# A change to a kernel

A Trainium2 kernel in raw Bass. Each change is traced through the code before it is run; then its result is given, and at the end why.

## The inputs

From the reference program:

~~~python
D_MODEL = 2048
BATCH = 1
SEQ = 256
DEPTH = 2
N_MIXERS = 3
EPS = 1e-6
SB_HEADS = 16
SB_HEAD_DIM = D_MODEL // SB_HEADS
SB_BLOCK = 128
GM_WIDTH = D_MODEL
GM_GROUPS = 16
GM_GROUP_DIM = GM_WIDTH // GM_GROUPS
GM_CHUNK = 128
RET_HEADS = 8
RET_QK_DIM = D_MODEL // RET_HEADS
RET_V_DIM = 2 * D_MODEL // RET_HEADS
RET_CHUNK = 128
ROPE_BASE = 10000.0
D_FF = -(-8 * D_MODEL // (3 * 256)) * 256
kernel_name = "hybrid_sb_gmlp_retention_trunk"
_drawn_inputs = setup_inputs
def setup_inputs(seed: int = 0) -> dict:
    key = jax.random.key(seed)
    ks = jax.random.split(key, 20)
    D, f32 = D_MODEL, jnp.float32
    n_sb = len(range(0, DEPTH, N_MIXERS))
    n_gm = len(range(1, DEPTH, N_MIXERS))
    n_ret = len(range(2, DEPTH, N_MIXERS))
    def w(k, shape, fan_in):
        return jax.random.normal(k, shape, f32) * (fan_in ** -0.5)
    def gain(k, shape):
        return 1.0 + 0.02 * jax.random.normal(k, shape, f32)
    return {
        "x": jax.random.normal(ks[0], (BATCH, SEQ, D), f32),
        "sb_norm": gain(ks[1], (n_sb, D)),
        "sb_w_qkv": w(ks[2], (n_sb, D, 3 * D), D),
        "sb_w_o": w(ks[3], (n_sb, D, D), D),
        "gm_norm": gain(ks[4], (n_gm, D)),
        "gm_w_in": w(ks[5], (n_gm, D, 2 * GM_WIDTH), D),
        "gm_v_norm": gain(ks[6], (n_gm, GM_WIDTH)),
        "gm_w_s": w(ks[7], (n_gm, GM_GROUPS, GM_CHUNK, GM_CHUNK), GM_CHUNK),
        "gm_b_s": 1.0 + 0.1 * jax.random.normal(ks[8], (n_gm, GM_GROUPS, GM_CHUNK), f32),
        "gm_w_o": w(ks[9], (n_gm, GM_WIDTH, D), GM_WIDTH),
        "ret_norm": gain(ks[10], (n_ret, D)),
        "ret_w_qkvg": w(ks[11], (n_ret, D, 6 * D), D),
        "ret_gn": gain(ks[12], (n_ret, 2 * D)),
        "ret_w_o": w(ks[13], (n_ret, 2 * D, D), 2 * D),
        "ffn_norm": gain(ks[14], (DEPTH, D)),
        "ffn_w_gate_up": w(ks[15], (DEPTH, D, 2 * D_FF), D),
        "ffn_w_down": w(ks[16], (DEPTH, D_FF, D), D_FF),
        "final_norm": gain(ks[17], (D,)),
    }
def setup_inputs(seed=0):
    import zlib
    import numpy as np
    out = dict(_drawn_inputs(seed))
    spreads = {}
    factors = {'sb_norm': 3.363,
     'gm_norm': 4.231,
     'gm_v_norm': 24.365,
     'ffn_norm': 3.083,
     'final_norm': 7.972,
     'gm_b_s': 2.741}
    for name, (base, spread) in spreads.items():
        noise = np.random.default_rng([zlib.crc32(name.encode()), seed]).standard_normal(out[name].shape)
        drawn = base * np.exp(spread * noise) if base else spread * noise
        out[name] = __import__('jax').numpy.asarray(drawn.astype(out[name].dtype))
    for name, factor in factors.items():
        out[name] = (out[name] * factor).astype(out[name].dtype)
    return out
~~~

## The kernel

This version passes the check below. Parts that the changes do not touch are left out, as marked.

~~~python
import concourse.bass as bass
from concourse import mybir
from contextlib import ExitStack
def hybrid_trunk(nc, x, sb_norm, sb_w_qkv, sb_w_o, gm_norm, gm_w_in, gm_v_norm, gm_w_s, gm_b_s, gm_w_o,
                 ffn_norm, ffn_w_gate_up, ffn_w_down, final_norm, out):
    f32 = mybir.dt.float32
    f32r = mybir.dt.float32r
    bf16 = mybir.dt.bfloat16
    ALU = mybir.AluOpType
    ACT = mybir.ActivationFunctionType
    AX = mybir.AxisListType
    P = 128
    Q = 32
    S, D = x.shape
    RT = S // P
    F = ffn_w_down.shape[1]
    CH = 512
    KD = D // P
    KF = F // P
    ND = D // CH
    NF = F // CH
    TC = CH // P
    A = (D - CH) // 2
    HEADS, DH = 16, D // 16
    HG = TC
    EPS = 1e-6
    SB_SCALE = float(DH) ** -0.5
    RING = 4
    LEAD = 3
    KP = 2
    PD = KD // KP
    PF = KF // KP
    assert PD % RING == 0 and 2 * PF % RING == 0
    AT_QKV = 0
    AT_SBO = AT_QKV + 3 * ND * PD
    AT_UP = [AT_SBO + ND * PD, 0]
    AT_DOWN = [AT_UP[0] + 2 * NF * PD, 0]
    AT_GMI = AT_DOWN[0] + ND * PF
    AT_GMO = AT_GMI + 2 * ND * PD
    AT_UP[1] = AT_GMO + ND * PD
    AT_DOWN[1] = AT_UP[1] + 2 * NF * PD
    PIECES = AT_DOWN[1] + ND * PF
    LATE = PD - TC // KP
    QK_FIRST = {15: (0, (0, 1)), 16: (0, (2, 3)), 17: (0, (4, 5)), 18: (0, (6, 7)), 19: (1, (0, 1)), 20: (1, (2,)),
                21: (1, (3, 4)), 22: (1, (5, 6)), 23: (1, (7,))}
    QK_ROUND = {PD * (1 + second) + 1 + n: (second, units) for second in range(2)
                for n, units in enumerate(((0, 1), (2,), (3,), (4,), (5,), (6,), (7,)))}
    PAIR = [(c, p) for ps in (range(LATE), range(LATE, PD)) for c in range(2) for p in ps]
    FIRST = PAIR + [(2, p) for p in range(PD)]
    SBO_PAIR = [(c, p) for c in range(2) for p in range(LATE)] + [(c, p) for p in range(LATE, PD) for c in range(2)]
    def half(v):
        return v % 2
    ctx = ExitStack()
    with ctx:
        def sb(name, shape, dt=f32):
            return ctx.enter_context(nc.sbuf_tensor(name, shape, dt))
        def sem(name):
            return ctx.enter_context(nc.semaphore(name))
        h = sb("h", [P, RT, D])
        xT = sb("xT", [P, KD, 2, S], f32r)
        xT_hi, xT_lo = xT[:, :, 0], xT[:, :, 1]
        raw = sb("raw", [P, RING, KP, CH])
        w_hi = sb("w_hi", [P, RING, KP, CH], f32r)
        w_lo = sb("w_lo", [P, RING, KP, CH], f32r)
# ... lines 65 to 85 left out
        HB = KF * S * 4
        def at(name, offset, shape, dt=f32):
            return nc.alloc_sbuf_tensor_at(name, shape, dt, offset=R0 + offset)
# ... lines 89 to 91 left out
        FREE = KD * S * 4
        CB = RT * CH * 4
# ... lines 94 to 98 left out
        ZW = 3 * P
        ZB = ZW * 4
# ... lines 101 to 113 left out
        acc = ctx.enter_context(nc.psum_tensor("acc", [P, 2 * RT * CH], f32))
        tp = [ctx.enter_context(nc.psum_tensor(f"tp{i}", [P, TC * S], f32)) for i in range(2)]
        raw_loaded = [sem(f"raw_loaded{i}") for i in range(RING)]
        hi_ready, lo_ready, used = sem("hi_ready"), sem("lo_ready"), sem("used")
# ... lines 118 to 120 left out
        x_loaded = [sem(f"x_loaded{c}") for c in range(ND)]
        x0_rest_loaded, w0_half_loaded = sem("x0_rest_loaded"), sem("w0_half_loaded")
        half_hi, half_lo, warm_filled = sem("half_hi"), sem("half_lo"), sem("warm_filled")
        n_turned = [sem(f"n{m}_turned") for m in range(4)]
        n_hi = [sem(f"n{m}_hi") for m in range(4)]
        n_lo = [sem(f"n{m}_lo") for m in range(4)]
# ... lines 127 to 150 left out
        rstd_r = [sem("rstd_r0"), sem("rstd_r1")]
        out_r0, out_act, out_dve, stored = sem("out_r0"), sem("out_act"), sem("out_dve"), sem("stored")
        block = ctx.enter_context(nc.Block())
        def fills(base, it, per, p):
            return base // RING + it * (per // RING) + p // RING + 1
        def acc_at(chunk, rt):
            return acc[:, bass.ds(half(chunk) * (RT * CH) + rt * CH, CH)]
        def acc_both(chunk):
            return acc[:, bass.ds(half(chunk) * (RT * CH), RT * CH)].rearrange("p (r n) -> p r n", r=RT)
        def tile(t, k):
            return t[:, bass.ds(k, 1), :].rearrange("p k t -> p (k t)")
        @block.sync
        def _(sp):
            def load_x(cs, done):
                sp.dma_start(h[:, :, cs], x[:, cs].rearrange("(r p) n -> p r n", p=P)).then_inc(done, 16)
            def load(base, it, per, p, src, k0):
                if not (base == 0 and isinstance(it, int) and it == 0 and p < RING):
                    sp.wait_ge(lo_ready, base + it * per + p - RING + 1)
                sp.dma_start(raw[:, p % RING], src[:, k0:k0 + KP, :]).then_inc(raw_loaded[p % RING], 16)
            qkv = sb_w_qkv[0].rearrange("(k p) n -> p k n", p=P)
            def first_round():
                for t, (sec, p) in enumerate(FIRST):
                    src = qkv[:, :, sec * D:sec * D + CH]
                    if t == 0:
                        sp.dma_start(raw[:, 0, 0:KP // 2], src[:, 0:KP // 2, :]).then_inc(w0_half_loaded, 16)
                        load_x(slice(0, CH // 2), x_loaded[0])
                        sp.dma_start(raw[:, 0, KP // 2:KP], src[:, KP // 2:KP, :]).then_inc(raw_loaded[0], 16)
                        load_x(slice(CH // 2, CH), x0_rest_loaded)
                        continue
                    if t in (2, 3, 5):
                        c = {2: 1, 3: 2, 5: 3}[t]
                        load_x(slice(c * CH, (c + 1) * CH), x_loaded[c])
                    load(AT_QKV, 0, 3 * PD, t, src, p * KP)
            def qkv_body(j):
                for sec in range(3):
                    src = qkv[:, :, bass.ds(j * CH + sec * D, CH)]
                    for p in range(PD):
                        load(AT_QKV, j, 3 * PD, sec * PD + p, src, p * KP)
            def square(base, w, first=0):
                src = w.rearrange("(k p) n -> p k n", p=P)
                with sp.Fori(first, w.shape[1] // CH) as c:
                    for p in range(PD):
                        load(base, c, PD, p, src[:, :, bass.ds(c * CH, CH)], p * KP)
# ... lines 194 to 232 left out
        def _(pool):
            for t, v in ((ident[:, :], 0.0), (below[:, :], 1.0), (upto[:, :], 1.0), (stop[:, :], 1.0),
                         (minus_half[:, :], -0.5), (left[:, ZW:ZW + 2], 1.0), (probT[:, :], 0.0)):
                nc.gpsimd.memset(t, v).then_inc(consts_filled, 1)
            pool.wait_ge(consts_filled, 7)
            def select(t, op, fill, base, pattern, mul):
                return nc.gpsimd.affine_select(out=t, in_=t, compare_op=op, fill=fill, base=base, pattern=pattern,
                                               channel_multiplier=mul)
            select(ident[:, :], ALU.not_equal, 1.0, 0, [[-1, P]], 1).then_inc(consts_ready, 1)
            select(below[:, :], ALU.is_gt, 0.0, 0, [[-1, P]], 1).then_inc(consts_ready, 1)
            select(upto[:, :], ALU.is_ge, 0.0, 0, [[1, P]], -1).then_inc(consts_ready, 1)
            select(stop[:, 0:P], ALU.is_ge, 0.0, 0, [[1, P]], -1).then_inc(consts_ready, 1)
            select(stop[:, P:3 * P], ALU.is_ge, 0.0, -P, [[1, 2 * P]], -1).then_inc(consts_ready, 1)
            for m, src in enumerate((ffn_norm[0], gm_norm[0], ffn_norm[1])):
                nc.gpsimd.dma_start(rows[m * KD:(m + 1) * KD, :],
                                    src.rearrange("(k p) -> k p", p=P)).then_inc(rows_loaded, 16)
            nc.gpsimd.dma_start(rows[3 * KD:4 * KD, :], gm_b_s[0]).then_inc(rows_loaded, 16)
            def power(m):
                pool.wait_ge(n_total[m], 1)
                nc.gpsimd.tensor_tensor(out=rstd[:, m, :], in0=total[:, m, :], in1=minus_half[:, :],
                                        op=ALU.pow).then_inc(n_rstd[m], 1)
            power(0)
            nc.gpsimd.dma_start(gain_bc[:, :], gm_v_norm[0:1, :].to_broadcast([P, D])).then_inc(vgain_loaded, 16)
            power(1)
            pool.wait_ge(used, AT_GMI)
            nc.gpsimd.dma_start(ws_raw[:, :, :], gm_w_s[0].rearrange("g t s -> t g s")).then_inc(ws_loaded, 16)
            power(2)
            power(5)
            pool.wait_ge(vn_ready, RT)
            nc.gpsimd.dma_start(gain_bc[:, :], final_norm[0:1, :].to_broadcast([P, D])).then_inc(fgain_loaded, 16)
            power(3)
            for r in range(RT):
                pool.wait_ge(total_r[r], 1)
                nc.gpsimd.tensor_tensor(out=rstd[:, 4, r:r + 1], in0=total[:, 4, r:r + 1],
                                        in1=minus_half[:, r:r + 1], op=ALU.pow).then_inc(rstd_r[r], 1)
        @block.scalar
        def _(act):
            act.dma_start(rows_first[:, :], sb_norm[0].rearrange("(k p) -> k p", p=P)).then_inc(first_loaded, 16)
            def split(base, it, per, p):
                act.wait_ge(raw_loaded[p % RING], 16 * fills(base, it, per, p))
                if not (base == 0 and isinstance(it, int) and it == 0 and p < RING):
                    act.wait_ge(used, base + it * per + p - RING + 1)
                nc.scalar.activation(w_hi[:, p % RING], raw[:, p % RING], ACT.Copy).then_inc(hi_ready, 1)
            def ahead(base, it, per, p):
                if not (base == AT_DOWN[1] and isinstance(it, int) and base + it * per + p + LEAD >= PIECES):
                    split(base, it, per, p + LEAD)
            def turned_gained(m, c, seen):
                act.wait_ge(n_turned[m], seen)
                for k in range(TC):
                    last = nc.scalar.activation(tile(xT_hi, c * TC + k),
                                                tp[0 if m or half(c) == 0 else 1][:, k * S:(k + 1) * S], ACT.Copy,
                                                scale=cols[:, bass.ds(c * TC + (m * KD + k), 1)])
                last.then_inc(n_hi[m], 1)
            def x_tiles_gained(ks, seen):
                act.wait_ge(n_turned[0], seen)
                for k in ks:
                    nc.scalar.activation(tile(xT_hi, k), tp[half(k // TC)][:, (k % TC) * S:(k % TC + 1) * S], ACT.Copy,
                                         scale=cols[:, k:k + 1]).then_inc(n_hi[0], 1)
            def split_half(p, n, done):
                ks = slice(n * KP // 2, (n + 1) * KP // 2)
                nc.scalar.activation(w_hi[:, p, ks], raw[:, p, ks], ACT.Copy).then_inc(done, 1)
            def squares(m, c, src):
                for r in range(RT):
                    last = nc.scalar.activation(junk[:, r], src[:, r], ACT.Square,
                                                accum_out=sumsq[:, m, r, bass.ds(c, 1)])
                last.then_inc(n_sq[m], 1)
            def carry(which, m, c):
                act.wait_ge(res_ready[which], c + 1)
                nc.scalar.activation(h[:, :, bass.ds(c * CH, CH)], res[:, :, :], ACT.Copy)
                squares(m, c, res)
            def norm_chunk(which, m, c):
                carry(which, m, c)
                turned_gained(m, c, c + 1)
            def q_or_k(j, sec, dst, done, t_end):
                act.wait_ge(used, AT_QKV + j * (3 * PD) + t_end)
                if not isinstance(j, int):
                    act.wait_ge(qk_turned, j * 2 - 1 + sec)
                for r in range(RT):
                    last = nc.scalar.activation(dst[:, r], acc_at(j * 3 + sec, r), ACT.Copy, scale=rstd[:, 0, r:r + 1])
                last.then_inc(done, 1)
            def qkT_copy(g, second):
                act.wait_ge(qk_turned, g * 2 + (1 + second))
                nc.scalar.activation((kT if second else qT)[:, :, :], (k_t if second else q_t)[:, :, :],
                                     ACT.Copy).then_inc(qkT_ready, 1)
            def v_scaled(j):
                act.wait_ge(used, AT_QKV + j * (3 * PD) + 3 * PD)
                for r in range(RT):
                    last = nc.scalar.activation(v_f[:, r], acc_at(j * 3 + 2, r), ACT.Copy, scale=rstd[:, 0, r:r + 1])
                last.then_inc(v_out, 1)
            def sigmoids(g, i):
                act.wait_ge(z_ready, g * HG + (i + 1))
                nc.scalar.activation(keep[:, :], tp[0][:, 0:ZW], ACT.Sigmoid, scale=-SB_SCALE)
                nc.scalar.activation(take[:, :], tp[0][:, 0:ZW], ACT.Sigmoid, scale=SB_SCALE).then_inc(sig_ready, 1)
            def probT_copy(g, i):
                act.wait_ge(pT_turned, i + 1)
                nc.scalar.activation(probT[:, :], tp[0][:, CH:CH + ZW], ACT.Copy).then_inc(pT_ready, 1)
            def probT_blocks(g, i, sources):
                if 0 in sources:
# ... lines 331 to 341 left out
            def o_high(g, i):
                act.wait_ge(o_ready, g * HG + (i + 1))
                nc.scalar.activation(tile(hid_hi, g * HG + i), tp[1][:, (i % 2) * CH:(i % 2) * CH + S],
                                     ACT.Copy).then_inc(o_hi, 1)
            def attention(g, t):
                if t == 1:
# ... lines 348 to 354 left out
                    if t == 9 + 4 * i:
                        o_high(g, i)
                    if t in (6 + 4 * i, 7 + 4 * i):
                        probT_blocks(g, i, ((0, 1), (2, 3))[t - 6 - 4 * i])
            act.wait_ge(w0_half_loaded, 16)
            split_half(0, 0, half_hi)
            act.wait_ge(rows_turned, 1)
            nc.scalar.activation(cols[:, 0:KD], tp[1][:, 0:KD], ACT.Copy).then_inc(cols_ready, 1)
            act.wait_ge(cols_ready, 1)
            x_tiles_gained((0, 1), 1)
            act.wait_ge(raw_loaded[0], 16)
            split_half(0, 1, hi_ready)
            x_tiles_gained((2, 3), 2)
            act.wait_ge(raw_loaded[1], 16)
            split_half(1, 0, half_hi)
            split_half(1, 1, hi_ready)
            x_tiles_gained((4, 5), 3)
            split(AT_QKV, 0, 3 * PD, 2)
            x_tiles_gained((6, 7), 3)
            def qkv_round(j, with_attention):
                for t in range(3 * PD):
                    if not with_attention and t == 1:
                        x_tiles_gained(range(2 * TC, 3 * TC), 4)
                    ahead(AT_QKV, j, 3 * PD, t)
                    if not with_attention:
                        if t == 8:
                            x_tiles_gained(range(3 * TC, 4 * TC), 5)
                        if 3 <= t < 3 + ND:
                            c = t - 3
                            if c:
                                act.wait_ge(n_sq[0], c)
                            if c == ND - 1:
                                act.wait_ge(x_loaded[c], 16)
                            squares(0, c, h[:, :, c * CH:(c + 1) * CH])
                        if t == 6:
                            act.wait_ge(rows_turned, 2)
                            nc.scalar.activation(cols[:, KD:5 * KD], tp[0][:, 0:4 * KD],
                                                 ACT.Copy).then_inc(cols_ready, 1)
                    if t == (PD - 1 if with_attention else PD + LATE - 1):
                        if not with_attention:
                            act.wait_ge(n_rstd[0], 1)
                        q_or_k(j, 0, q_s, q_out, t + 1)
                    if t == 2 * PD - 1:
                        q_or_k(j, 1, k_s, k_out, 2 * PD)
                    if t == 3 * PD - 1:
                        v_scaled(j)
                    if with_attention:
                        attention(j - 1, t)
# ... lines 403 to 406 left out
            for s in range(2 * PD):
# ... lines 408 to 419 left out
                if s == 2 * PD - 1:
                    norm_chunk(0, 1, 0)
            def residual_rest(which, m, base, first):
                with act.Fori(first, ND) as c:
                    for p in range(PD):
                        ahead(base, c, PD, p)
                        if p == 1:
                            carry(which, m, c - 1)
                        if p == 6:
                            turned_gained(m, c - 1, c)
            residual_rest(0, 1, AT_SBO, 2)
            def gate_silu(layer, i, pieces=PD):
                act.wait_ge(used, AT_UP[layer] + pieces + i * (2 * PD))
                for r in range(RT):
                    last = nc.scalar.activation(gate[:, r], acc_at(0, r), ACT.Silu,
                                                scale=rstd[:, 1 + 2 * layer, r:r + 1])
                last.then_inc(gate_ready[layer], 1)
            def hidden_high(layer, i):
                act.wait_ge(f_turned[layer], i + 1)
                nc.scalar.activation(hid_hi[:, bass.ds(i * TC, TC), :],
                                     tp[1][:, :].rearrange("p (k t) -> p k t", k=TC), ACT.Copy).then_inc(f_hi[layer], 1)
# ... lines 441 to 470 left out
            def gelu(c, dst, pieces=PD):
                act.wait_ge(used, AT_GMI + pieces + c * PD)
                for r in range(RT):
                    last = nc.scalar.activation(dst[r], acc_at(c, r), ACT.Gelu_apprx_tanh, scale=rstd[:, 2, r:r + 1])
                last.then_inc(gelu_ready, 1)
# ... lines 476 to 491 left out
            def y_high(c):
                act.wait_ge(y_turned, c + 1)
                nc.scalar.activation(hid_hi[:, bass.ds(c * TC, TC), :],
                                     tp[0][:, :].rearrange("p (k t) -> p k t", k=TC), ACT.Copy).then_inc(y_hi, 1)
            def u_chunk(c, carried):
                for p in range(PD):
                    ahead(AT_GMI + ND * PD, c, PD, p)
                    if p == 6 and carried:
                        y_high(c - 1)
                    if p == PD - 1:
                        gelu(c + ND, [u_s[:, r] for r in range(RT)])
# ... lines 503 to 511 left out
            def mean_squares(r, c):
                return nc.scalar.activation(junk[:, r], h[:, r, c * CH:(c + 1) * CH], ACT.Square, scale=float(D) ** -0.5,
                                            accum_out=sumsq[:, 4, r, c:c + 1])
            def final_squares(c):
                act.wait_ge(res_ready[3], c + 1)
                for r in range(RT):
                    last = mean_squares(r, c)
                last.then_inc(n_sq[4], 1)
# ... lines 520 to 531 left out
            act.wait_ge(rstd_r[1], 1)
            nc.scalar.activation(h[:, 1, A:D - CH], h[:, 1, A:D - CH], ACT.Copy, scale=rstd[:, 4, 1:2]).then_inc(out_act, 1)
            act.wait_ge(out_act, 1)
            act.dma_start(out.rearrange("(r p) n -> p r n", p=P)[:, 1, A:D - CH], h[:, 1, A:D - CH]).then_inc(stored, 16)
        @block.vector
        def _(dve):
            def split(base, it, per, p):
                dve.wait_ge(hi_ready, base + it * per + p + 1)
                nc.vector.tensor_tensor(w_lo[:, p % RING], raw[:, p % RING], w_hi[:, p % RING].bitcast(f32),
                                        ALU.subtract).then_inc(lo_ready, 1)
            def ahead(base, it, per, p):
                if not (base == AT_DOWN[1] and isinstance(it, int) and base + it * per + p + LEAD >= PIECES):
                    split(base, it, per, p + LEAD)
            def gained_low(m, c, seen):
                dve.wait_ge(n_hi[m], seen)
                for k in range(TC):
                    last = nc.vector.scalar_tensor_tensor(
                        out=tile(xT_lo, c * TC + k), in0=tp[0 if m or half(c) == 0 else 1][:, k * S:(k + 1) * S],
                        scalar=cols[:, bass.ds(c * TC + (m * KD + k), 1)], in1=tile(xT_hi, c * TC + k).bitcast(f32),
                        op0=ALU.mult, op1=ALU.subtract)
                last.then_inc(n_lo[m], 1)
            def x_tiles_low(ks):
                for k in ks:
                    dve.wait_ge(n_hi[0], k // 2 * 2 + 2)
                    nc.vector.scalar_tensor_tensor(
                        out=tile(xT_lo, k), in0=tp[half(k // TC)][:, (k % TC) * S:(k % TC + 1) * S],
                        scalar=cols[:, k:k + 1], in1=tile(xT_hi, k).bitcast(f32), op0=ALU.mult,
                        op1=ALU.subtract).then_inc(n_lo[0], 1)
            def split_half(p, n, ready, seen, done):
                ks = slice(n * KP // 2, (n + 1) * KP // 2)
                dve.wait_ge(ready, seen)
                nc.vector.tensor_tensor(w_lo[:, p, ks], raw[:, p, ks], w_hi[:, p, ks].bitcast(f32),
                                        ALU.subtract).then_inc(done, 1)
            def turn_res(p, ready, seen, done):
                units = ((0, 1), (2,), (3,), (4,), (5,), (6, 7))[p] if p < 6 else ()
                if p == 0:
                    dve.wait_ge(ready, seen)
                for n in units:
                    for b in (2 * (n % 2), 2 * (n % 2) + 1):
                        a = n // 2
                        last = nc.vector.transpose(
                            tp[0][b * Q:(b + 1) * Q, :].rearrange("p (k r q t) -> p k r q t", k=TC, r=RT, q=4)[:, :, :, a],
                            res[a * Q:(a + 1) * Q, :, :].rearrange("p r (k q c) -> p k r q c", k=TC, q=4)[:, :, :, b])
                if p == 5:
                    last.then_inc(done, 1)
            def mean_square(m, seen):
                dve.wait_ge(n_sq[m], seen)
                nc.vector.tensor_reduce(out=total[:, m, :], in_=sumsq[:, m], op=ALU.add, axis=AX.X).then_inc(n_step[m], 1)
                dve.wait_ge(n_step[m], 1)
                nc.vector.tensor_scalar(total[:, m, :], total[:, m, :], 1.0 / D, EPS, ALU.mult,
                                        ALU.add).then_inc(n_total[m], 1)
            def add_residual(which, chunk, seen, dst):
                dve.wait_ge(used, seen)
                nc.vector.tensor_tensor(dst, acc_both(chunk), h[:, :, bass.ds(chunk * CH, CH)],
                                        ALU.add).then_inc(res_ready[which], 1)
            def turn_x(c, units):
                if 0 in units:
                    dve.wait_ge(x_loaded[c], 16)
                    dve.wait_ge(n_lo[0], TC * (c - 1))
                for n in units:
                    for b in (2 * (n % 2), 2 * (n % 2) + 1):
                        a = n // 2
                        last = nc.vector.transpose(
                            tp[c % 2][b * Q:(b + 1) * Q, :].rearrange("p (k r q t) -> p k r q t", k=TC, r=RT,
                                                                       q=4)[:, :, :, a],
                            h[a * Q:(a + 1) * Q, :, c * CH:(c + 1) * CH].rearrange("p r (k q c) -> p k r q c", k=TC,
                                                                                   q=4)[:, :, :, b])
                if 7 in units:
                    last.then_inc(n_turned[0], 1)
# ... lines 601 to 624 left out
            def turn_blocks(g, i):
                dve.wait_ge(prob_ready, g * HG + (i + 1))
                if i:
                    dve.wait_ge(pT_ready, g * HG + i)
                nc.vector.transpose(prob_blk[:, :], prob[:, :]).then_inc(blocks_turned, 1)
            def o_low(g, i):
                dve.wait_ge(o_hi, g * HG + (i + 1))
                nc.vector.tensor_tensor(tile(hid_lo, g * HG + i), tp[1][:, (i % 2) * CH:(i % 2) * CH + S],
                                        tile(hid_hi, g * HG + i).bitcast(f32), ALU.subtract).then_inc(o_lo, 1)
            def attention(g, t):
                for i in range(HG):
                    if t == 5 + 4 * i:
                        break_stick(g, i)
                        turn_blocks(g, i)
                for i in range(HG):
                    if t == 9 + 4 * i:
                        o_low(g, i)
            nc.vector.memset(junk[:, :, :], 0.0).then_inc(warm_filled, 1)
            split_half(0, 0, half_hi, 1, half_lo)
            dve.wait_ge(cols_ready, 1)
            x_tiles_low((0, 1))
            split_half(0, 1, hi_ready, 1, lo_ready)
            x_tiles_low((2, 3))
            split_half(1, 0, half_hi, 2, half_lo)
            split_half(1, 1, hi_ready, 2, lo_ready)
            x_tiles_low((4, 5))
            split(AT_QKV, 0, 3 * PD, 2)
            x_tiles_low((6, 7))
            dve.wait_ge(consts_ready, 5)
            def qkv_round(j, with_attention):
                for t in range(3 * PD):
                    if t == 1 and not with_attention:
                        x_tiles_low(range(2 * TC, 3 * TC))
                    ahead(AT_QKV, j, 3 * PD, t)
                    if not with_attention:
                        if 2 <= t < 8:
                            turn_x(3, ((0, 1), (2,), (3,), (4,), (5,), (6, 7))[t - 2])
                        if t == 7:
                            mean_square(0, ND)
                        if t == 9:
                            x_tiles_low(range(3 * TC, 4 * TC))
                    if with_attention:
                        attention(j - 1, t)
                    qk = QK_ROUND if with_attention else QK_FIRST
                    if t in qk:
                        turn_qk(j, *qk[t])
# ... lines 671 to 674 left out
            for s in range(2 * PD):
# ... lines 676 to 684 left out
                if s == 2 * PD - 1:
                    gained_low(1, 0, 1)
                    dve.wait_ge(n_sq[1], 1)
                    add_residual(0, 1, AT_SBO + 2 * PD, res[:, :, :])
            def residual_rest(which, m, base, first):
                with dve.Fori(first, ND) as c:
                    for p in range(PD):
                        ahead(base, c, PD, p)
                        turn_res(p, res_ready[which], c, n_turned[m])
                        if p == 7:
                            gained_low(m, c - 1, c)
                        if p == PD - 1:
                            dve.wait_ge(n_sq[m], c)
                            add_residual(which, c, base + PD + c * PD, res[:, :, :])
            residual_rest(0, 1, AT_SBO, 2)
            def up_out(layer, i):
                dve.wait_ge(used, AT_UP[layer] + 2 * PD + i * (2 * PD))
                dve.wait_ge(gate_ready[layer], i + 1)
                for r in range(RT):
                    last = nc.vector.scalar_tensor_tensor(
                        out=res[:, r], in0=acc_at(1, r), scalar=rstd[:, 1 + 2 * layer, r:r + 1], in1=gate[:, r],
                        op0=ALU.mult, op1=ALU.mult)
                last.then_inc(f_res[layer], 1)
            def turn_hidden(layer, i, n):
                if n == 0:
                    dve.wait_ge(f_res[layer], i + 1)
                for b in (2 * (n % 2), 2 * (n % 2) + 1):
                    a = n // 2
                    last = nc.vector.transpose(
                        tp[1][b * Q:(b + 1) * Q, :].rearrange("p (k r q t) -> p k r q t", k=TC, r=RT, q=4)[:, :, :, a],
                        res[a * Q:(a + 1) * Q, :, :].rearrange("p r (k q c) -> p k r q c", k=TC, q=4)[:, :, :, b])
                if n == 7:
                    last.then_inc(f_turned[layer], 1)
            def hidden_low(layer, i):
                dve.wait_ge(f_hi[layer], i + 1)
                ks = bass.ds(i * TC, TC)
                nc.vector.tensor_tensor(hid_lo[:, ks, :], tp[1][:, :].rearrange("p (k t) -> p k t", k=TC),
                                        hid_hi[:, ks, :].bitcast(f32), ALU.subtract).then_inc(f_lo[layer], 1)
# ... lines 723 to 760 left out
            def v_stats(c):
                dve.wait_ge(gelu_ready, c + 1)
                for r in range(RT):
                    last = nc.vector.bn_stats(tile(stats[:, r], c), vn[:, r, bass.ds(c * CH, CH)])
                last.then_inc(stats_ready, 1)
# ... lines 766 to 776 left out
            def turn_ws(n):
                a, b = n // 4, n % 4
                last = nc.vector.transpose(wsT[b * Q:(b + 1) * Q, :, a * Q:(a + 1) * Q],
                                           ws_raw[a * Q:(a + 1) * Q, :, b * Q:(b + 1) * Q])
                if n == 15:
                    last.then_inc(wsT_ready, 1)
# ... lines 783 to 789 left out
            def norm_v(r):
                dve.wait_ge(n_rstd[5], 1)
                nc.vector.tensor_scalar(vn[:, r], vn[:, r], moments[:, r, 0:1], rstd[:, 5, r:r + 1], ALU.subtract,
                                        ALU.mult).then_inc(vn_step, 1)
                dve.wait_ge(vn_step, r + 1)
                nc.vector.tensor_tensor(vn[:, r], vn[:, r], gain_bc[:, :], ALU.mult).then_inc(vn_ready, 1)
            def ws_mask(c):
                for g in range(TC):
                    last = nc.vector.tensor_tensor(ws_cur[:, g], tile(wsT, c * TC + g), upto[:, :], ALU.mult)
                last.then_inc(ws_cur_ready, 1)
            def gated(c):
                dve.wait_ge(mixed_ready, c + 1)
                dve.wait_ge(gelu_ready, c + (ND + 1))
                for r in range(RT):
                    for g in range(TC):
                        cs = slice(g * P, (g + 1) * P)
                        last = nc.vector.scalar_tensor_tensor(
                            out=res[:, r, cs], in0=tp[1][:, r * CH + g * P:r * CH + (g + 1) * P],
                            scalar=cols[:, bass.ds(c * TC + (4 * KD + g), 1)], in1=u_s[:, r, cs],
                            op0=ALU.add, op1=ALU.mult)
                last.then_inc(y_ready, 1)
            def y_low(c):
                dve.wait_ge(y_hi, c + 1)
                ks = bass.ds(c * TC, TC)
                nc.vector.tensor_tensor(hid_lo[:, ks, :], tp[0][:, :].rearrange("p (k t) -> p k t", k=TC),
                                        hid_hi[:, ks, :].bitcast(f32), ALU.subtract).then_inc(y_lo, 1)
# ... lines 816 to 851 left out
            def part_mean_square():
                nc.vector.tensor_reduce(out=total[:, 4, :], in_=sumsq[:, 4, :, 0:ND - 1], op=ALU.add,
                                        axis=AX.X).then_inc(part_step, 1)
                dve.wait_ge(part_step, 1)
                nc.vector.tensor_scalar(total[:, 4, :], total[:, 4, :], EPS, None, ALU.add).then_inc(part_ready, 1)
            def gain_final(c):
                dve.wait_ge(n_sq[4], c + 1)
                for r in range(RT):
                    last = nc.vector.tensor_tensor(h[:, r, c * CH:(c + 1) * CH], h[:, r, c * CH:(c + 1) * CH],
                                                   gain_bc[:, c * CH:(c + 1) * CH], ALU.mult)
                last.then_inc(gained, 1)
# ... lines 863 to 877 left out
            def last_add(r):
                nc.vector.tensor_tensor(h[:, r, last_cs], acc_at(ND - 1, r), h[:, r, last_cs],
                                        ALU.add).then_inc(res_ready[3], 1)
                dve.wait_ge(res_ready[3], ND + r)
                nc.vector.tensor_tensor(res[:, r], h[:, r, last_cs], gain_bc[:, last_cs],
                                        ALU.mult).then_inc(last_gained, 1)
            def last_rstd(r):
                dve.wait_ge(n_sq[4], ND + r)
                nc.vector.tensor_tensor(total[:, 4, r:r + 1], sumsq[:, 4, r, ND - 1:ND], total[:, 4, r:r + 1],
                                        ALU.add).then_inc(total_r[r], 1)
                dve.wait_ge(rstd_r[r], 1)
            def scaled(dst, src, r):
                return nc.vector.tensor_scalar(dst, src, rstd[:, 4, r:r + 1], None, ALU.mult)
            dve.wait_ge(part_ready, 1)
# ... lines 892 to 897 left out
            scaled(h[:, 0, last_cs], res[:, 0], 0).then_inc(out_r0, 1)
            dve.wait_ge(used, PIECES)
            last_add(1)
            last_rstd(1)
            scaled(h[:, 1, 0:A // 3], h[:, 1, 0:A // 3], 1).then_inc(out_dve, 1)
            scaled(h[:, 1, A // 3:A], h[:, 1, A // 3:A], 1).then_inc(out_dve, 1)
            dve.wait_ge(last_gained, 2)
            scaled(h[:, 1, last_cs], res[:, 1], 1).then_inc(out_dve, 1)
        @block.tensor
        def _(pe):
            def piece(base, it, per, p, chunk, k0, K, hi, lo, first=False):
                if first and p < 2:
                    pe.wait_ge(half_lo, p + 1)
                elif first:
                    pe.wait_ge(lo_ready, base + it * per + p + 1)
                else:
                    pe.wait_ge(hi_ready, base + it * per + p + 1)
                    for k in range(KP):
                        kt = k0 + k
                        for r in range(RT):
                            rs = slice(r * P, (r + 1) * P)
                            for part in (hi, lo):
                                nc.tensor.matmul(acc_at(chunk, r), part[:, kt, rs], w_hi[:, p % RING, k],
                                                 start=(kt == 0 and part is hi), stop=False)
                    pe.wait_ge(lo_ready, base + it * per + p + 1)
                    for k in range(KP):
                        kt = k0 + k
                        for r in range(RT):
                            last = nc.tensor.matmul(acc_at(chunk, r), hi[:, kt, r * P:(r + 1) * P],
                                                    w_lo[:, p % RING, k], start=False, stop=(kt == K - 1))
                    last.then_inc(used, 1)
                    return
                for k in range(KP):
                    kt = k0 + k
                    if first:
                        if p == 0 and k == KP // 2:
                            turn_x0(1, x0_rest_loaded)
                        if p < 2 and k == KP // 2:
                            pe.wait_ge(lo_ready, p + 1)
                        pe.wait_ge(n_lo[0], kt + 1)
                    for r in range(RT):
                        rs = slice(r * P, (r + 1) * P)
                        dst = acc_at(chunk, r)
                        nc.tensor.matmul(dst, hi[:, kt, rs], w_hi[:, p % RING, k], start=(kt == 0), stop=False)
                        nc.tensor.matmul(dst, hi[:, kt, rs], w_lo[:, p % RING, k], start=False, stop=False)
                        last = nc.tensor.matmul(dst, lo[:, kt, rs], w_hi[:, p % RING, k], start=False,
                                                stop=(kt == K - 1))
                last.then_inc(used, 1)
            def turn(dst, src):
                for k in range(TC):
                    for r in range(RT):
                        last = nc.tensor.transpose(dst[:, k * S + r * P:k * S + (r + 1) * P],
                                                   src[:, r, k * P:(k + 1) * P], ident[:, :])
                return last
            def turn_rows(dst, src, n):
                nc.tensor.transpose(dst, src[:, :], ident[0:n, 0:n]).then_inc(rows_turned, 1)
            def turn_x(c):
                pe.wait_ge(x_loaded[c], 16)
                if c == 1:
                    pe.wait_ge(cols_ready, 1)
                if c >= 2:
                    pe.wait_ge(n_lo[0], TC * (c - 1))
                turn(tp[c % 2], h[:, :, c * CH:(c + 1) * CH]).then_inc(n_turned[0], 1)
            def turn_x0(u, loaded):
                pe.wait_ge(loaded, 16)
                for k in (2 * u, 2 * u + 1):
                    for r in range(RT):
                        last = nc.tensor.transpose(tp[0][:, k * S + r * P:k * S + (r + 1) * P],
                                                   h[:, r, k * P:(k + 1) * P], ident[:, :])
                last.then_inc(n_turned[0], 1)
            def warm_up(n):
                pe.wait_ge(warm_filled, 1)
                for _ in range(n):
                    nc.tensor.matmul(acc[:, 0:CH], junk[:, 0, 0:P], junk[:, 0, :], start=True, stop=True)
            def scores(g, i):
                if i == 0:
                    pe.wait_ge(qkT_ready, g * 2 + 2)
                    pe.wait_ge(v_out, g + 1)
                else:
                    pe.wait_ge(sig_ready, g * HG + i)
                for r in range(RT):
                    keys = (r + 1) * P
                    dst = tp[0][:, r * P:r * P + keys]
                    rs = slice(r * P, (r + 1) * P)
                    last = nc.tensor.matmul(dst, qT[:, i, rs], kT[:, i, 0:keys], start=True, stop=True)
                last.then_inc(z_ready, 1)
            def turn_prob(g, i):
                pe.wait_ge(prob_ready, g * HG + (i + 1))
                if i:
                    pe.wait_ge(pT_ready, g * HG + i)
                for b in range(3):
                    last = nc.tensor.transpose(tp[0][:, CH + b * P:CH + (b + 1) * P], prob[:, b * P:(b + 1) * P],
                                               ident[:, :])
                last.then_inc(pT_turned, 1)
            def values(g, i):
                pe.wait_ge(pT_ready, g * HG + (i + 1))
                if i >= 2:
                    pe.wait_ge(o_lo, g * HG + (i - 1))
                o = tp[1][:, (i % 2) * CH:(i % 2) * CH + S]
                hs = slice(i * P, (i + 1) * P)
                for n, (dst, cs) in enumerate(((o, slice(0, 2 * P)), (o[:, P:2 * P], slice(2 * P, 3 * P)))):
                    last = nc.tensor.matmul(dst, v_f[:, n, hs], probT[:, cs], start=(n == 0), stop=(n == 1))
                last.then_inc(o_ready, 1)
            def attention(g, t):
                for i in range(HG):
                    if t == 5 + 4 * i:
                        scores(g, i)
                for i in range(HG):
                    if t == 9 + 4 * i:
                        values(g, i)
            def first_round():
                for t, (sec, p) in enumerate(FIRST):
                    if sec == 2 and p == 0:
                        pe.wait_ge(q_out, 1)
                    piece(AT_QKV, 0, 3 * PD, t, sec, p * KP, KD, xT_hi, xT_lo, first=sec == 0)
                    if t < 2:
                        turn_x(1 + t)
                    if t == 5:
                        pe.wait_ge(rows_loaded, 4 * 16)
                        turn_rows(tp[0][:, 0:4 * KD], rows, 4 * KD)
            def qkv_round(j):
                for sec in range(3):
                    for p in range(PD):
                        t = sec * PD + p
                        if p == 0:
                            pe.wait_ge((k_out, v_out, q_out)[sec], j + (1 if sec == 2 else 0))
                        piece(AT_QKV, j, 3 * PD, t, j * 3 + sec, p * KP, KD, xT_hi, xT_lo)
                        attention(j - 1, t)
            warm_up(7)
            pe.wait_ge(consts_ready, 1)
            pe.wait_ge(first_loaded, 16)
            turn_rows(tp[1][:, 0:KD], rows_first, KD)
            turn_x0(0, x_loaded[0])
            warm_up(4)
            first_round()
            with pe.Fori(1, ND) as j:
                qkv_round(j)
            g = ND - 1
            pe.wait_ge(k_out, ND)
            for s, (c, p) in enumerate(SBO_PAIR):
                if p * KP >= (ND - 1) * TC and c == 0:
                    pe.wait_ge(o_lo, p * KP + KP)
                elif s == 0:
# ... lines 1041 to 1052 left out
            pe.wait_ge(res_ready[0], 1)
            turn(tp[0], res).then_inc(n_turned[1], 1)
            def residual_rest(which, base, hi, lo, first):
                with pe.Fori(first, ND) as c:
                    for p in range(PD):
                        piece(base, c, PD, p, c, p * KP, KD, hi, lo)
                    pe.wait_ge(res_ready[which], c)
            residual_rest(0, AT_SBO, hid_hi, hid_lo, 2)
            def ffn_up(layer, which):
                m = 1 + 2 * layer
                for t, (sec, p) in enumerate(PAIR):
                    if sec == 0 and p * KP % TC == 0:
                        pe.wait_ge(n_lo[m], p * KP // TC + 1)
                    if sec == 1 and p == 0:
                        pe.wait_ge(res_ready[which], ND)
# ... lines 1068 to 1125 left out
            ROWWISE = 2 * PF - RING
# ... lines 1127 to 1155 left out
_INS = ["x", "sb_norm", "sb_w_qkv", "sb_w_o", "gm_norm", "gm_w_in", "gm_v_norm", "gm_w_s", "gm_b_s", "gm_w_o",
        "ffn_norm", "ffn_w_gate_up", "ffn_w_down", "final_norm"]
def kernel(**inputs):
# ... lines 1159 to 1164 left out
    for name in _INS:
# ... lines 1166 to 1171 left out
        args.append(nc.dram_tensor(f"in_{name}", a.shape, _mybir.dt.from_np(a.dtype), kind="ExternalInput").ap())
    rows, width = arrays["in_x"].shape
    out = nc.dram_tensor("out_0", (rows, width), _mybir.dt.float32, kind="ExternalOutput").ap()
# ... lines 1175 to 1178 left out
~~~

## The check

Each version is built for the chip and then run in the instruction-level simulator with its race detector on. The run must end, and the outputs must be finite and agree with the reference within bounds. A version can fail by a data race, a semaphore race, a deadlock, NaN or inf, wrong values, a read of memory that it has not written, or a refusal by the build. The simulator fills memory that was never written with NaN and refuses most reads of bytes that still belong to an earlier tile.

## Change 1, to the kernel above

~~~diff
--- before.py
+++ after.py
@@ -361,13 +361,15 @@
             act.wait_ge(rows_turned, 1)
             nc.scalar.activation(cols[:, 0:KD], tp[1][:, 0:KD], ACT.Copy).then_inc(cols_ready, 1)
             act.wait_ge(cols_ready, 1)
-            x_tiles_gained((0, 1), 1)
+            x_tiles_gained((0,), 1)
+            x_tiles_gained((1,), 1)
             act.wait_ge(raw_loaded[0], 16)
             split_half(0, 1, hi_ready)
-            x_tiles_gained((2, 3), 2)
             act.wait_ge(raw_loaded[1], 16)
             split_half(1, 0, half_hi)
+            x_tiles_gained((2,), 2)
             split_half(1, 1, hi_ready)
+            x_tiles_gained((3,), 2)
             x_tiles_gained((4, 5), 3)
             split(AT_QKV, 0, 3 * PD, 2)
             x_tiles_gained((6, 7), 3)
@@ -552,7 +554,7 @@
                 last.then_inc(n_lo[m], 1)
             def x_tiles_low(ks):
                 for k in ks:
-                    dve.wait_ge(n_hi[0], k // 2 * 2 + 2)
+                    dve.wait_ge(n_hi[0], k + 1 if k < TC else k // 2 * 2 + 2)
                     nc.vector.scalar_tensor_tensor(
                         out=tile(xT_lo, k), in0=tp[half(k // TC)][:, (k % TC) * S:(k % TC + 1) * S],
                         scalar=cols[:, k:k + 1], in1=tile(xT_hi, k).bitcast(f32), op0=ALU.mult,
@@ -644,9 +646,10 @@
             dve.wait_ge(cols_ready, 1)
             x_tiles_low((0, 1))
             split_half(0, 1, hi_ready, 1, lo_ready)
-            x_tiles_low((2, 3))
             split_half(1, 0, half_hi, 2, half_lo)
+            x_tiles_low((2,))
             split_half(1, 1, hi_ready, 2, lo_ready)
+            x_tiles_low((3,))
             x_tiles_low((4, 5))
             split(AT_QKV, 0, 3 * PD, 2)
             x_tiles_low((6, 7))
@@ -906,42 +909,22 @@
         @block.tensor
         def _(pe):
             def piece(base, it, per, p, chunk, k0, K, hi, lo, first=False):
-                if first and p < 2:
-                    pe.wait_ge(half_lo, p + 1)
-                elif first:
-                    pe.wait_ge(lo_ready, base + it * per + p + 1)
-                else:
-                    pe.wait_ge(hi_ready, base + it * per + p + 1)
-                    for k in range(KP):
-                        kt = k0 + k
-                        for r in range(RT):
-                            rs = slice(r * P, (r + 1) * P)
-                            for part in (hi, lo):
-                                nc.tensor.matmul(acc_at(chunk, r), part[:, kt, rs], w_hi[:, p % RING, k],
-                                                 start=(kt == 0 and part is hi), stop=False)
-                    pe.wait_ge(lo_ready, base + it * per + p + 1)
-                    for k in range(KP):
-                        kt = k0 + k
-                        for r in range(RT):
-                            last = nc.tensor.matmul(acc_at(chunk, r), hi[:, kt, r * P:(r + 1) * P],
-                                                    w_lo[:, p % RING, k], start=False, stop=(kt == K - 1))
-                    last.then_inc(used, 1)
-                    return
+                pe.wait_ge(hi_ready, base + it * per + p + 1)
                 for k in range(KP):
                     kt = k0 + k
                     if first:
-                        if p == 0 and k == KP // 2:
-                            turn_x0(1, x0_rest_loaded)
-                        if p < 2 and k == KP // 2:
-                            pe.wait_ge(lo_ready, p + 1)
                         pe.wait_ge(n_lo[0], kt + 1)
                     for r in range(RT):
                         rs = slice(r * P, (r + 1) * P)
-                        dst = acc_at(chunk, r)
-                        nc.tensor.matmul(dst, hi[:, kt, rs], w_hi[:, p % RING, k], start=(kt == 0), stop=False)
-                        nc.tensor.matmul(dst, hi[:, kt, rs], w_lo[:, p % RING, k], start=False, stop=False)
-                        last = nc.tensor.matmul(dst, lo[:, kt, rs], w_hi[:, p % RING, k], start=False,
-                                                stop=(kt == K - 1))
+                        for part in (hi, lo):
+                            nc.tensor.matmul(acc_at(chunk, r), part[:, kt, rs], w_hi[:, p % RING, k],
+                                             start=(kt == 0 and part is hi), stop=False)
+                pe.wait_ge(lo_ready, base + it * per + p + 1)
+                for k in range(KP):
+                    kt = k0 + k
+                    for r in range(RT):
+                        last = nc.tensor.matmul(acc_at(chunk, r), hi[:, kt, r * P:(r + 1) * P],
+                                                w_lo[:, p % RING, k], start=False, stop=(kt == K - 1))
                 last.then_inc(used, 1)
             def turn(dst, src):
                 for k in range(TC):
@@ -958,9 +941,9 @@
                 if c >= 2:
                     pe.wait_ge(n_lo[0], TC * (c - 1))
                 turn(tp[c % 2], h[:, :, c * CH:(c + 1) * CH]).then_inc(n_turned[0], 1)
-            def turn_x0(u, loaded):
+            def turn_x0(ks, loaded):
                 pe.wait_ge(loaded, 16)
-                for k in (2 * u, 2 * u + 1):
+                for k in ks:
                     for r in range(RT):
                         last = nc.tensor.transpose(tp[0][:, k * S + r * P:k * S + (r + 1) * P],
                                                    h[:, r, k * P:(k + 1) * P], ident[:, :])
@@ -969,6 +952,31 @@
                 pe.wait_ge(warm_filled, 1)
                 for _ in range(n):
                     nc.tensor.matmul(acc[:, 0:CH], junk[:, 0, 0:P], junk[:, 0, :], start=True, stop=True)
+            def early_products(p, k, part, weight):
+                kt = p * KP + k
+                for r in range(RT):
+                    last = nc.tensor.matmul(acc_at(0, r), part[:, kt, r * P:(r + 1) * P], weight[:, p, k],
+                                            start=(kt == 0 and part is xT_hi and weight is w_hi), stop=False)
+                return last
+            def early_piece(p):
+                pe.wait_ge(half_hi, p + 1)
+                pe.wait_ge(n_hi[0], p * KP + 1)
+                early_products(p, 0, xT_hi, w_hi)
+                if p == 0:
+                    turn_x0((2, 3), x0_rest_loaded)
+                if p == 1:
+                    turn_x(1)
+                pe.wait_ge(half_lo, p + 1)
+                early_products(p, 0, xT_hi, w_lo)
+                pe.wait_ge(n_lo[0], p * KP + 1)
+                early_products(p, 0, xT_lo, w_hi)
+                pe.wait_ge(hi_ready, p + 1)
+                pe.wait_ge(n_hi[0], p * KP + 2)
+                early_products(p, 1, xT_hi, w_hi)
+                pe.wait_ge(lo_ready, p + 1)
+                early_products(p, 1, xT_hi, w_lo)
+                pe.wait_ge(n_lo[0], p * KP + 2)
+                early_products(p, 1, xT_lo, w_hi).then_inc(used, 1)
             def scores(g, i):
                 if i == 0:
                     pe.wait_ge(qkT_ready, g * 2 + 2)
@@ -1009,9 +1017,12 @@
                 for t, (sec, p) in enumerate(FIRST):
                     if sec == 2 and p == 0:
                         pe.wait_ge(q_out, 1)
-                    piece(AT_QKV, 0, 3 * PD, t, sec, p * KP, KD, xT_hi, xT_lo, first=sec == 0)
                     if t < 2:
-                        turn_x(1 + t)
+                        early_piece(t)
+                    else:
+                        piece(AT_QKV, 0, 3 * PD, t, sec, p * KP, KD, xT_hi, xT_lo, first=sec == 0)
+                    if t == 1:
+                        turn_x(2)
                     if t == 5:
                         pe.wait_ge(rows_loaded, 4 * 16)
                         turn_rows(tp[0][:, 0:4 * KD], rows, 4 * KD)
@@ -1027,8 +1038,8 @@
             pe.wait_ge(consts_ready, 1)
             pe.wait_ge(first_loaded, 16)
             turn_rows(tp[1][:, 0:KD], rows_first, KD)
-            turn_x0(0, x_loaded[0])
-            warm_up(4)
+            turn_x0((0, 1), x_loaded[0])
+            warm_up(2)
             first_round()
             with pe.Fori(1, ND) as j:
                 qkv_round(j)
~~~

### Trace

1. Hunks in diff order.
- ACT prologue: tiles 0 and 1 in two calls; tiles 2 and 3 move after `split_half(1, 0, half_hi)` and `split_half(1, 1, hi_ready)`. Touches `xT_hi`, `tp[0]`, `n_turned[0]`, `n_hi[0]`.
- `x_tiles_low`: the wait becomes `k + 1` for `k < TC`. Touches `tp[0]`, `xT_lo`.
- DVE prologue: tiles 2 and 3 move between the halves of weight piece 1.
- `piece`: one path for all pieces; the first-chunk branch with `half_lo` and `turn_x0` goes.
- `turn_x0` takes a list of k.
- New `early_products` and `early_piece`: `acc`, `w_hi`, `w_lo`, `half_hi`, `half_lo`, `n_hi[0]`, `n_lo[0]`, `used`.
- `first_round`: pieces 0 and 1 use `early_piece`; `turn_x(1)` moves inside piece 1.
- The second warm-up shrinks from 4 to 2.

2. PSUM geometry. `acc` holds 2·2·512 = 2048 fp32 columns, four banks. Each `tp` is 4·256 = 1024 columns, two banks, so all 16 KiB per partition are used. In `tp[0]`, tile k takes columns k·256 to k·256+255: tiles 0 and 1 share its first bank, tiles 2 and 3 its second.

3. Does the new ACT order deadlock with PE? ACT gives `half_hi`=1, `cols_ready`=1, then `n_hi[0]`=2 after `n_turned[0]`≥1, which `turn_x0((0, 1), x_loaded[0])` supplies. It then gives `hi_ready`=1 and `half_hi`=2. Tile 2 needs `n_turned[0]`≥2. PE reaches `turn_x0((2, 3), x0_rest_loaded)` after `half_hi`≥1 and `n_hi[0]`≥1, both available earlier. Tiles 4 and 5 need 3, from `turn_x(1)`, which follows `half_hi`≥2 and `n_hi[0]`≥3. Both come before ACT waits for 3. No cycle there.

4. DVE order: `half_lo`=1, `n_lo[0]`=1 and 2, `lo_ready`=1, `half_lo`=2, tile 2 at `n_hi[0]`≥3, `lo_ready`=2 after `hi_ready`≥2, tile 3 at 4. PE piece 0 asks for `half_lo`≥1, `n_lo`≥1, `hi_ready`≥1, `n_hi`≥2, `lo_ready`≥1, `n_lo`≥2. Piece 1 asks for 2, 3, 2, 4, 2, 4 of the same. Each is supplied without needing a later PE instruction. The DMA queue's first wait is at t=4, on `lo_ready`≥1; x chunk 1 is issued at t=2, before it. These waits close.

5. Are the accumulation flags sound? The first product of `early_products(0, 0, xT_hi, w_hi)` has start true for r=0 and r=1, each in its own bank. All the other early products have start and stop false. `part is xT_hi` compares the same closure object that is passed. For sec 0, `piece` now starts at kt=4, so its start is never true there, and its last w_lo product at kt=15 has stop. Warm-up matmuls write bank 0 of `acc` before the start. The 12 early products of a piece are the same 12 as before (two k, two r, three pairs). Values are intact.

6. Are operands of the common `piece` ordered? For p=2, `hi_ready`≥3 covers `w_hi`; `n_lo[0]`≥5 and 6 cover both halves of the x tiles, since DVE waits on `n_hi` first. `lo_ready`≥3 covers `w_lo`. A middle piece p=4 needs tiles 8 and 9. These come from `turn_x(2)`, which is issued after piece 1 and waits for `n_lo[0]`≥4. The last of LATE, p=5, needs tiles 10 and 11 of the same turn. For later chunks the code equals the old non-first path. `used` still rises once per piece.

7. Are `tp` overwrites safe? `turn_x(1)` writes `tp[1]` after `cols_ready`≥1, so ACT has read the row transpose. `turn_x0((2, 3))` writes the second bank of `tp[0]` while ACT or DVE may read only the first. `turn_x(2)` waits for four low tiles, hence for both readers of `tp[0]`. PE writes close by these waits.

8. Do ACT and DVE meet in one bank? Formerly DVE waited `k // 2 * 2 + 2`: tile 0 waited for 2, so both ACT reads of that bank had finished. Now tile 0 waits for `n_hi[0]`≥1. ACT raises that on completing tile 0 and next issues tile 1 directly, since `x_tiles_gained((1,), 1)` only waits for `n_turned[0]`≥1, already met. So ACT reads `tp[0]` columns 256 to 511 while DVE's `scalar_tensor_tensor` reads columns 0 to 255: one bank, all four quadrants.

9. Does any line order those two reads? ACT tile 1 waits on no DVE semaphore, and DVE tile 0 does not wait for `n_hi[0]`=2. DVE arrives early: before it come only `split_half(0, 0, ...)` and `cols_ready`≥1, and ACT raised `cols_ready` before tile 0. So the overlap is likely in time as well as unordered. The PSUM page of the Trainium skill states that ScalarE-read against VectorE-read in one bank and quadrant collides, disjoint columns included, and returns wrong data. That both are reads does not excuse it.

10. The second bank has the same gap: DVE tile 2 waits for 3, while ACT tile 3 follows `split_half(1, 1, hi_ready)` and waits only for `n_turned[0]`≥2. DVE tile 2 may be delayed or not, and no line separates them. Tiles 4 to 7 keep the pair wait, as do tiles 8 to 15, so the pair rule still protects those banks.

11. Weighing. Semaphore counts, products, flags and PE overwrites hold. The wait lowered to `k + 1` leaves ACT and DVE unordered in a shared bank, first at tiles 0 and 1, then at tiles 2 and 3. The forecast is a bank conflict reported at the first pair. The remaining doubt is whether the detector counts two reads of one bank; if it does not, nothing else found would fail.

Verdict before the run: it fails with a data race (chance of passing: 23 in 100).

### Result

The version failed with a data race.

~~~text
PsumBankConflict: PSUM bank conflict (core 0): DVE READ(tp0) and the earlier Activation READ(tp0) both use PSUM bank 4, partitions 0-31, and nothing orders them: the earlier instruction is Activation instruction #5 and engine DVE is only synchronized with Activation instructions through #4.
Prior Instruction I-1804 : ACT Activation wait:S[n0_turned]>=1 out=[dt.float32r@xT_set+512:[[8192, 128], [1, 256]]] in=[dt.float32@tp0_set+256:[[1024, 128], [1, 256]], 0, dt.float32@cols_set+1:[[80, 128], [1, 1]], 0] func=ActivationFunctionType.Copy  update:S[n0_hi]++1
Current Instruction I-3930 : DVE TensorScalarPtr wait:S[n0_hi]>=1 out=[dt.float32r@xT_set+256:[[8192, 128], [1, 256]]] in=[dt.float32@tp0_set:[[1024, 128], [1, 256]], dt.float32@cols_set:[[80, 128], [1, 1]], dt.float32@xT_set:[[8192, 128], [1, 256]]] op0=AluOpType.mult reverse0=False op1=AluOpType.subtract reverse1=False apply_transpose=False is_tensor_scalar_addr=False is_scalar_tensor_tensor=True is_tensor_tensor_scan=False negate_second_output=False  update:S[n0_lo]++1
~~~

## Trying a fix

Steps 8 and 9 found this fault: the message's `n0_hi>=1` is DVE tile 0, and Activation instruction #5 is tile 1, reading `tp0_set+256` in bank 4. Restoring the pair wait orders it, and also closes step 10's gap between tiles 2 and 3.

~~~diff
--- before.py
+++ after.py
@@ -555,5 +555,5 @@
             def x_tiles_low(ks):
                 for k in ks:
-                    dve.wait_ge(n_hi[0], k + 1 if k < TC else k // 2 * 2 + 2)
+                    dve.wait_ge(n_hi[0], k // 2 * 2 + 2)
                     nc.vector.scalar_tensor_tensor(
                         out=tile(xT_lo, k), in0=tp[half(k // TC)][:, (k % TC) * S:(k % TC + 1) * S],
~~~

DVE tiles 0 and 1 now wait for count 2, tiles 2 and 3 for count 4, so both ACT reads of each bank come first. The new risk is a cycle at tile 2, ahead of DVE's second half of piece 1. ACT reaches count 4 needing only the loads and `n_turned[0]`>=2, which PE gives inside piece 0 before it waits on DVE for `half_lo`. PE's early products keep their own waits. A pass is likely. Chance of passing: 93 in 100.

The patched version passed the check.

The pass bears out the pair wait: the message is gone and no cycle appeared; the patched version was not run on a chip. The patch cures the fault at both pairs, though no run tested the second alone. It gives up the change's `k + 1` wait, so DVE tile 0 no longer overlaps ACT tile 1, nor DVE tile 2 ACT tile 3. The forecast's "needing only the loads and `n_turned[0]`>=2" is false: ACT also waits for `rows_turned` ≥ 1, which PE supplies earlier.

## Why change 1 failed

In the kernel before, the wait `k // 2 * 2 + 2` held DVE until both ACT reads of the bank were done.

The deciding rule is in the message and on the PSUM page of the Trainium skill: ScalarE and VectorE reads of one bank and quadrant collide even at disjoint columns, and mostly return wrong data. Results on a chip would be at risk whenever the two reads overlap in time (not run).

The trace in hindsight. Steps 8 and 9 decided it. Step 9 has one false detail: "before it come only `split_half(0, 0, ...)` and `cols_ready`≥1"; the DVE stream first runs `nc.vector.memset(junk[:, :, :], 0.0)`. The missing order does not depend on it. Step 1 also misplaces DVE tile 3: only tile 2 goes between the halves of weight piece 1, and `x_tiles_low((3,))` follows `split_half(1, 1, hi_ready, 2, lo_ready)`, as step 4 has it. The result settles step 11's doubt: the checker does count two reads of one bank. Step 10's second gap, tiles 2 and 3 in bank 5, is real by the code but was not reported; the patched version does not have it, since DVE tile 2 now waits for `n_hi[0]` ≥ 4.

To carry over. When a wait on another engine's progress is loosened from a pair of tiles to one tile, check whether the pair shares a PSUM bank and a 32-partition quadrant: accesses there by two different engines need an order, two reads and different columns included.
